# A change to a kernel

A Trainium2 kernel in Tile. Each change is traced through the code before it is run; then its result is given, and at the end why.

## The inputs

From the reference program:

~~~python
D_MODEL = 1024
BATCH = 1
SEQ = 512
DEPTH = 2
DEC_BATCH = 8
DEC_SEQ = 1
PAST_LEN = 1024
PAGE_SIZE = 128
RET_HEADS = 4
RET_DK = 64
RET_DV = 128
RET_CHUNK = 128
ATT_HEADS = 4
KV_HEADS = 2
HEAD_DIM = 64
WINDOW = 128
ATT_BLOCK = 128
CONV_CH = 256
CONV_K = 31
FFN_DIM = 2816
EPS = 1e-6
NEG_INF = -1e30
SPLITS = (RET_HEADS * RET_DK, RET_HEADS * RET_DK, RET_HEADS * RET_DV, RET_HEADS * RET_DV,
          ATT_HEADS * HEAD_DIM, KV_HEADS * HEAD_DIM, KV_HEADS * HEAD_DIM, 2 * CONV_CH)
IN_DIM = sum(SPLITS)
MIX_DIM = RET_HEADS * RET_DV + ATT_HEADS * HEAD_DIM + CONV_CH
kernel_name = 'hymba_style_retention_swa_conformer_step'
_drawn_inputs = setup_inputs
def setup_inputs(seed: int = 0) -> dict:
    key = jax.random.key(seed)
    ks = iter(jax.random.split(key, 32))
    f32 = jnp.float32
    def nrm(shape, scale):
        return jax.random.normal(next(ks), shape, f32) * scale
    def gain(shape):
        return 1.0 + nrm(shape, 0.1)
    swa_buf = min(WINDOW, PAST_LEN)
    return {
        'x_prompt': nrm((BATCH, SEQ, D_MODEL), 1.0),
        'x_sample': nrm((DEC_BATCH, DEC_SEQ, D_MODEL), 1.0),
        'state_ret': nrm((DEPTH, DEC_BATCH, RET_HEADS, RET_DK, RET_DV), 0.5),
        'cache_k_win': nrm((DEPTH, DEC_BATCH, swa_buf, KV_HEADS, HEAD_DIM), 1.0),
        'cache_v_win': nrm((DEPTH, DEC_BATCH, swa_buf, KV_HEADS, HEAD_DIM), 1.0),
        'state_conv': nrm((DEPTH, DEC_BATCH, CONV_K - 1, CONV_CH), 0.5),
        'ffn1_norm': gain((DEPTH, D_MODEL)),
        'ffn1_wg': nrm((DEPTH, D_MODEL, FFN_DIM), D_MODEL ** -0.5),
        'ffn1_wu': nrm((DEPTH, D_MODEL, FFN_DIM), D_MODEL ** -0.5),
        'ffn1_wd': nrm((DEPTH, FFN_DIM, D_MODEL), FFN_DIM ** -0.5),
        'mix_norm': gain((DEPTH, D_MODEL)),
        'w_in': nrm((DEPTH, D_MODEL, IN_DIM), D_MODEL ** -0.5),
        'ret_norm_g': gain((DEPTH, RET_HEADS, RET_DV)),
        'q_norm_g': gain((DEPTH, HEAD_DIM)),
        'k_norm_g': gain((DEPTH, HEAD_DIM)),
        'sinks': nrm((DEPTH, ATT_HEADS), 0.5),
        'conv_w': nrm((DEPTH, CONV_K, CONV_CH), CONV_K ** -0.5),
        'conv_b': nrm((DEPTH, CONV_CH), 0.02),
        'conv_ln_g': gain((DEPTH, CONV_CH)),
        'conv_ln_b': nrm((DEPTH, CONV_CH), 0.02),
        'conv_pw': nrm((DEPTH, CONV_CH, CONV_CH), CONV_CH ** -0.5),
        'w_out': nrm((DEPTH, MIX_DIM, D_MODEL), MIX_DIM ** -0.5),
        'ffn2_norm': gain((DEPTH, D_MODEL)),
        'ffn2_wg': nrm((DEPTH, D_MODEL, FFN_DIM), D_MODEL ** -0.5),
        'ffn2_wu': nrm((DEPTH, D_MODEL, FFN_DIM), D_MODEL ** -0.5),
        'ffn2_wd': nrm((DEPTH, FFN_DIM, D_MODEL), FFN_DIM ** -0.5),
    }
def setup_inputs(seed=0):
    import zlib
    import numpy as np
    out = dict(_drawn_inputs(seed))
    spreads = {}
    factors = {'q_norm_g': 3.873, 'sinks': 8.0, 'conv_b': 3.648, 'conv_ln_b': 7.222}
    for name, (base, spread) in spreads.items():
        noise = np.random.default_rng([zlib.crc32(name.encode()), seed]).standard_normal(out[name].shape)
        drawn = base * np.exp(spread * noise) if base else spread * noise
        out[name] = __import__('jax').numpy.asarray(drawn.astype(out[name].dtype))
    for name, factor in factors.items():
        out[name] = (out[name] * factor).astype(out[name].dtype)
    return out
~~~

## The kernel

This version passes the check below. Parts that the changes do not touch are left out, as marked.

~~~python
import math
from contextlib import ExitStack
import numpy as np
import concourse.bass as bass
import concourse.tile as tile
from concourse import mybir
from concourse._compat import with_exitstack
F32 = mybir.dt.float32
F32R = mybir.dt.float32r
AF = mybir.ActivationFunctionType
ALU = mybir.AluOpType
AX = mybir.AxisListType
DEPTH, D, SEQ, NB = 2, 1024, 512, 8
KD = D // 128
NT = SEQ + NB
HN = NT // 2
FFN = 2816
NF = FFN // 128
PAIRED = (5, 6, 7, 9, 10, 11, 13, 14, 15, 17, 18, 20, 21)
GROUPS = ((0, 8, True), (8, 16, True), (16, 22, False))
JP = 4
CK = 31
EPS = 1e-6
UNIT = 2 * NT
CT = 8
PC = JP * 128
PRODUCTS = ("a11", "s1", "s2", "a12", "s3", "s4", "a22")
LNEXP, SILU = "natural_log_exp_and_others", "silu_and_others"
P_OFF, P_COLS = {}, 0
for _n, _w in (
    ("ffn1_norm", KD), ("mix_norm", KD), ("ffn2_norm", KD), ("ret_g", 4), ("q_g", 1), ("k_g", 1),
    ("sinks", 4), ("sink32", 1), ("conv_w", 2 * CK), ("conv_b", 2), ("ln_g", 2), ("ln_b", 2),
):
    P_OFF[_n] = P_COLS
    P_COLS += _w
C_OFF, C_COLS = {}, 0
for _n, _w in (
    ("ident", 128), ("kdec", 4), ("cd", 2), ("gs", 2), ("bias", 1024), ("decT", 512), ("qdec", 256), ("bias32", 128),
    ("blk64", 128),
):
    C_OFF[_n] = C_COLS
    C_COLS += _w
C_MIX = C_OFF["bias"]
def shape_constants():
    c = np.zeros((128, C_COLS), np.float64)
    def put(name, a):
        a = np.asarray(a, np.float64)
        a = a.reshape(a.shape[0], -1)
        c[: a.shape[0], C_OFF[name] : C_OFF[name] + a.shape[1]] = a
    h = np.arange(4)
    lg = np.log1p(-np.exp2(-5.0 - h))
    slope = np.exp2(-2.0 * (h + 1.0))
    p = np.arange(128)
    put("ident", np.eye(128))
    j, i = p[:, None, None], p[None, None, :]
    put("decT", np.where(i >= j, 0.125 * np.exp(-lg[None, [0, 2, 1, 3], None] * (j + 1)), 0.0))
    head = 2 * np.arange(2)[None, :] + (p // 64)[:, None]
    put("qdec", np.exp(lg[head][:, :, None] * (i + 1)))
    put("kdec", 0.125 * np.exp(lg[None, :] * (127 - p[:, None])))
    put("cd", np.exp(lg[head] * 128))
    put("gs", np.exp(lg[head]))
    dist = p[:, None, None] + 128 - np.arange(256)[None, None, :]
    put("bias", np.where((dist >= 0) & (dist < 128), -slope[None, :, None] * dist, -1e30))
    r = np.arange(32)
    put("bias32", -slope[r // 8][:, None] * ((128 - p) % 128)[None, :])
    put("blk64", ((p // 64)[:, None] == (p // 64)[None, :]) / 64.0)
    return c.astype(np.float32)
ORDER = """
CG0 al nrm h nrm pw l nrm pw h nrm l nrm CG0 rd RK0 CG0 CA0 h RK0 l CA1 CA0 h CG0 t l t t t CG1 t h t l t t t t CA1 t
RV1 h CG1 t CG1 l t t t t RV2 h t t RV1 l t t t t RV3 t RV1 h t RV2 l t t t t t RK1 h l t RV3 RV2 t ts ts RV1 RK1 t h
l RV2 RV1 RK1 RK1 RV2 RQ0 RK1 CG1 t t t t RQ0 t t h t l t t t t RQ1 RV3 RV0 h RQ1 qr l t t t t t RG0 t h t RV0 l t t t
RG0 t t RV0 AQ0 h t RG0 l t t t t AQ1 h AQ0 l t t RV0 h RV3 AQ1 RV3 RV0 t ri2 t AQ1 rv ri0 rv AQ1 RK0 cv ri0 AQ0 AQ0
rl AK0 AQ1 cv ri2 AQ1 rs0 cv RK0 rs0 AQ1 l h rs1 AV0 l rs1 AK0 AK0 RG1 h AK0 AV0 l AV0 rm RG1 h RG1 l AQ0 rm rm cv AQ0
RG2 AQ0 cv qs cv RG3 h RG2 cv l RG2 cv h RG3 AV0 RG3 cv AV0 RK0 kv cv kv cv kv AK0 l AK0 ri2 AK0 AK0 ri0 ri2 s1 ri0 n0
n2 s1 n1 n0 n3 s0 n3 n2 s0 n0 n1 n0 s3 s1 g0 n2 s1 n1 n2 g0 s1 n1 g2 n3 g1 s1 g1 g0 n3 g3 s0 s1 sa s2 g2 s3 g1 g3 s3
s1 s1 g2 g3 s0 s0 s1 sa a0 s3 s3 s2 a1 sa a0 s2 sa a2 a1 h s2 s2 l s3 a2 a3 s3 sa s3 a3 h sa s0 l s3 sa s0 s3 s0 sa s0
s2 a4 s0 s2 a5 a4 a6 a5 sa h s2 a6 a7 s2 s2 b0 l h l b1 b0 b0 b1 b0 b0 b2 h b0 b1 b1 b2 b1 b2 b1 b2 b3 l b4 h b3 b3 l
b2 b3 b5 b4 b3 b2 b4 b3 b4 b6 h b5 b5 l b4 b5 b7 a7 b6 b5 b4 b5 b6 b6 b7 b6 b7 b6 b7 b7 b7
""".split()
START = "x0 h0 x1 s0 s1 h1 x2 x3 s2 h2 x4 s3 x5 s4 h3 x6 s5 x7 s6 s7 c2".split()
OUT = dict(a=("R0", "R1", "R2", "R3"), b=("A0", "A1", "C0", "C1"))
def ffn_steps():
    steps = [("hidden", f) for f in range(NF)]
    for n, g in reversed(list(enumerate(GROUPS))):
        steps.insert(min(g[1] + 1, NF), ("down", n))
    return steps
def ffn_tiles(first, gate, up):
    return [(o, k) for k in range(KD) for o in (gate, up)] if first else [(o, k) for o in (gate, up) for k in range(KD)]
def streams():
    w_in = [n for i, n in enumerate(ORDER) if len(n) == 3 and n[:2].isupper() and n not in ORDER[:i]]
    w_out = [(r, int(n[1])) for i, n in enumerate(ORDER) if n[0] in OUT and n[1:].isdigit() and n not in ORDER[:i] for r in OUT[n[0]]]
    return w_in, w_out
MIX_CHUNKS = (len(streams()[0]) * KD + len(streams()[1])) // CT
RAW = 4
@with_exitstack
def step_kernel(ctx: ExitStack, tc: tile.TileContext, io: dict):
    nc = tc.nc
    def pool(name, bufs, **kw):
        return ctx.enter_context(tc.tile_pool(name=name, bufs=bufs, **kw))
    const = pool("const", 1)
    wraw = pool("wraw", RAW)
    wspl = pool("wspl", 3)
    units = pool("units", 22)
    work = pool("work", 6)
    small = pool("small", 1)
    psum = pool("psum", 4, space=bass.MemoryType.PSUM)
    dram = pool("dram", 2, space=bass.MemoryType.DRAM)
    x = const.tile([128, KD, NT], F32, name="x")
    xh = const.tile([128, KD, NT], F32R, name="xh")
    xl = const.tile([128, KD, NT], F32R, name="xl")
    acc = const.tile([128, NT], F32, name="acc")
    R = const.tile([128, NT], F32, name="R")
    Rd = const.tile([128, 2, NT], F32, name="Rd")
    par = const.tile([128, DEPTH, P_COLS], F32, name="par")
    cc = const.tile([128, C_MIX], F32, name="cc")
    mixc = []
    epst = const.tile([128, 1], F32, name="epst")
    ones = {}
    def cst(name, *shape):
        n = int(np.prod(shape))
        c = C_OFF[name]
        if c < C_MIX:
            a = cc[:, c : c + n]
        else:
            c -= C_MIX
            a = mixc[c // 1024][:, c % 1024 : c % 1024 + n]
        if len(shape) == 2:
            a = a.rearrange("p (a b) -> p a b", a=shape[0])
        return a
    def prm(l, name, i=0, n=1):
        o = P_OFF[name] + i
        return par[:, l, o : o + n]
    ident = cst("ident", 128)
    def v2(t):
        return t.rearrange("p (a b) -> p a b", a=2)
    def unit(dt=F32):
        return units.tile([128, UNIT], dt, tag="m", name="m")
    def load_mix_constants():
        mixc[:] = [unit() for _ in range(2)]
        for t, a in zip(mixc, io["cm"]):
            nc.gpsimd.dma_start(t[:, :1024], a)
    def wt(name, n=NT, dt=F32, bufs=None):
        return work.tile([128, n], dt, tag="t", name=name)
    def ptile():
        return psum.tile([128, 2, 512], F32, tag="o", name="o")
    NCH = io["w"].shape[0]
    seq, slot = [], [0]
    def add_chunks(n):
        for _ in range(n):
            seq.append(("chunk", chunk[0]))
            slot.append(slot[-1] + 2)
            chunk[0] += 1
    def add_products(n):
        for _ in range(n):
            for name in PRODUCTS:
                seq.append((name, chunk[0]))
                slot.append(slot[-1] + 1)
            chunk[0] += 2
    chunk = [0]
    for _ in range(DEPTH):
        for part in range(3):
            if part == 1:
                add_chunks(MIX_CHUNKS)
                continue
            for step, n in ffn_steps():
                if step == "hidden" and n in PAIRED:
                    add_products(1)
                elif step == "hidden":
                    add_chunks(2 * KD // CT)
                elif GROUPS[n][2]:
                    add_products(KD // 2)
# ... lines 172 to 175 left out
    at, nxt, loaded, pending = [0, 0], [0], [0], []
    def load(dma=True):
        while loaded[0] < NCH and (loaded[0] < RAW or loaded[0] - RAW in done):
            i = loaded[0]
            loaded[0] += 1
            raw[i] = wraw.tile([128, CT * 128], F32, tag="w", name="w")
            if dma:
                nc.sync.dma_start(raw[i], io["w"][i])
    def sums(u):
# ... lines 185 to 191 left out
        (a21, a11), (a22, a12) = ((raw[j][:, :PC], raw[j][:, PC:]) for j in (i, i + 1))
        if name == "s1":
            nc.vector.tensor_add(Rd[:, 0, :PC], a21, a22)
        elif name == "s2":
            nc.vector.tensor_sub(a21, a21, a11)
            nc.vector.tensor_add(Rd[:, 1, :PC], a21, a22)
        elif name == "s4":
            nc.vector.tensor_sub(Rd[:, 0, :PC], a12, Rd[:, 1, :PC])
    def source(u):
        name, i = seq[u]
        if name == "chunk":
            return raw[i]
        if name[0] == "a":
            return dict(a11=raw[i][:, PC:], a12=raw[i + 1][:, PC:], a22=raw[i + 1][:, :PC])[name]
        return raw[i][:, :PC] if name == "s3" else Rd[:, int(name == "s2"), :PC]
    def parts_of(u):
        tag = ("wh", "wl")
        if seq[u][0] == "chunk":
            return tuple(wspl.tile([128, CT * 128], F32R, tag=t, name=t) for t in tag)
        t = tag[slot[u] % 2]
        w = wspl.tile([128, CT * 128], F32R, tag=t, name=t)
        return w[:, :PC], w[:, PC:]
    def split_hi():
        u = nxt[0]
        if u < len(seq):
            nxt[0] += 1
            load()
            sums(u)
            spl[u] = parts_of(u)
            nc.scalar.copy(spl[u][0], source(u))
            pending.append(u)
    def split_lo(n=9):
        for u in pending[:n]:
            h, lo = spl[u]
            nc.vector.tensor_sub(lo, source(u), h.bitcast(F32))
            name, i = seq[u]
            if name in ("chunk", "s3", "a22"):
                done.add(i + (name == "a22"))
                load()
        del pending[:n]
    def ahead(u):
        old = len(pending)
        while nxt[0] < len(seq) and slot[nxt[0] + 1] - slot[u] <= 6:
            split_hi()
        if seq[u][0] == "chunk":
            split_lo()
        else:
            split_lo(old)
            sums(nxt[0])
            sums(nxt[0] + 1)
    def next_tile(look=True):
        u, c = at
        if c == 0 and look:
            ahead(u)
        at[:] = (u, c + 1) if c + 1 < CT else (u + 1, 0)
        s = slice(c * 128, (c + 1) * 128)
        return spl[u][0][:, s], spl[u][1][:, s]
# ... lines 249 to 252 left out
        at[0] = u + 1
# ... lines 254 to 262 left out
    def mm3(o, w, vh, vl, first, last):
        for i, (a, b) in enumerate(((w[0], vl), (w[0], vh), (w[1], vh))):
            for s in range(2):
                nc.tensor.matmul(
                    o[:, s, :HN], lhsT=a, rhs=b[:, s * HN : (s + 1) * HN],
                    start=first and i == 0, stop=last and i == 2,
                )
    act = [None]
    def table(name):
        if act[0] != name:
            nc.scalar.preload_act_table_set(name)
            act[0] = name
    def split(h, lo, src):
        nc.scalar.copy(h, src)
        nc.vector.tensor_sub(lo, src, h.bitcast(F32))
    def colsum(o, w, parts):
        for i, v in enumerate(parts):
            for s in range(2):
                nc.tensor.matmul(
                    o[:, s, :HN], lhsT=w, rhs=v[:, s * HN : (s + 1) * HN],
                    start=i == 0, stop=i == len(parts) - 1,
                )
    def run(parts):
        for _ in parts:
            pass
    def rsqrt(out, o):
        m = o[:, :, :HN]
        y0, t = wt("y0"), wt("nt")
        table(LNEXP)
        nc.scalar.activation(v2(y0), m, AF.Ln, bias=epst)
        nc.scalar.activation(y0, y0, AF.Exp, scale=-0.5)
        nc.scalar.activation(t, y0, AF.Square, scale=math.sqrt(0.5))
        yield
        nc.vector.scalar_tensor_tensor(v2(t), m, epst[:, :1], v2(t), op0=ALU.add, op1=ALU.mult)
        nc.vector.scalar_tensor_tensor(out, t, 1.5, y0, op0=ALU.subtract, op1=ALU.mult, reverse0=True)
    def prep(l, gain, k):
# ... lines 299 to 304 left out
        yield
        s = acc if k == 0 else wt("sq")
        nc.scalar.activation(s, x[:, k], AF.Square)
        yield
# ... lines 309 to 311 left out
    def norm():
        ah, al = wt("ah", dt=F32R), wt("al", dt=F32R)
        nc.scalar.copy(ah, acc)
        yield
        nc.vector.tensor_sub(al, acc, ah.bitcast(F32))
        yield
        o = ptile()
        colsum(o, ones[1024], (ah, al))
        yield
        yield from rsqrt(R, o)
        yield
    waiting = []
    def advance():
        while waiting:
            try:
                next(waiting[0])
                return True
            except StopIteration:
                del waiting[0]
    def flush():
        while advance():
            pass
    def gated(t, u):
        table(SILU)
        nc.scalar.activation(t, t, AF.Silu)
        yield
        nc.vector.tensor_mul(u, u, t)
        yield
    def hidden(norm, first):
        og, ou = ptile(), ptile()
        for i, (o, k) in enumerate(ffn_tiles(first, og, ou)):
            mm3(o, next_tile(), xh[:, k], xl[:, k], k == 0, k == KD - 1)
            if i % 2:
                advance()
        if first:
            run(norm)
        t, u = wt("t"), wt("u")
        nc.vector.tensor_mul(v2(t), og[:, :, :HN], v2(R))
        nc.vector.tensor_mul(v2(u), ou[:, :, :HN], v2(R))
        return t, u
    def sums4(u, w):
        (b11, b12), (b21, b22) = ((z[:, :HN], z[:, HN:]) for z in (u, w))
        nc.vector.tensor_sub(b22, b12, b22)
        nc.vector.tensor_sub(b12, b12, b11)
        nc.vector.tensor_sub(b11, b11, b22)
        nc.vector.tensor_sub(b21, b21, b11)
        return u, w
    MEET = dict(a11=(0, 0), a12=(0, 1), s4=(0, 2), s2=(1, 0), s1=(1, 1), a22=(1, 2), s3=(1, 3))
    def meet(b, t):
        return {n: (b, t)[i][c] for n, (i, c) in MEET.items()}
    def halves(h, lo):
        return [tuple(z[:, i * HN : (i + 1) * HN] for z in (h, lo)) for i in range(4)]
    def sum_parts(th, tl, u, w):
        sums4(u, w)
        yield
        for i, src in enumerate((u, w)):
            nc.scalar.copy(th[:, i * NT : (i + 1) * NT], src)
        yield
        for i, src in enumerate((u, w)):
            c = slice(i * NT, (i + 1) * NT)
            nc.vector.tensor_sub(tl[:, c], src, th[:, c].bitcast(F32))
        yield
    def input_sums(l, name, j, xs):
        th, tl = unit(F32R), unit(F32R)
        e, o = 2 * j, 2 * j + 1
        b = [tuple(z[:, k, h * HN : (h + 1) * HN] for z in (xh, xl)) for k, h in ((e, 0), (o, 0), (o, 1))]
        xs.append(meet(b, halves(th, tl)))
        xg = wt("xg"), wt("xg")
        for t, k in zip(xg, (e, o)):
            nc.scalar.activation(t, x[:, k], AF.Copy, scale=prm(l, name, k))
        yield
        yield from sum_parts(th, tl, *xg)
# ... lines 384 to 397 left out
    def two_parts(u, hs):
        h = v2(unit(F32R))
        hs.append((h[:, 0], h[:, 1]))
        nc.scalar.copy(h[:, 0], u)
        yield
        nc.vector.tensor_sub(h[:, 1], u, h[:, 0].bitcast(F32))
        yield
    def seven(blocks, late, last, early=None):
# ... lines 406 to 409 left out
        advance()
        product("s1", m5, blocks, True)
        if early:
            early(m5)
        advance()
        product("s2", c22, blocks, False)
        nc.scalar.copy(c12, c22)
        advance()
        product("a12", c11, blocks, False)
        advance()
        product("s3", c22, blocks, False)
        nc.scalar.copy(c21, c22)
        advance()
# ... lines 423 to 428 left out
    def pair_down(m, blocks):
        def add(half, src, i=0, n=2):
            d = x[:, m + i : m + i + n, half * HN : (half + 1) * HN]
            nc.vector.scalar_tensor_tensor(d, src, 0.5, d, op0=ALU.mult, op1=ALU.add)
        def late(c12, c22, m5):
            add(1, c22.unsqueeze(1), 1, 1)
            add(1, c12.unsqueeze(1), 0, 1)
            add(1, m5.unsqueeze(1).to_broadcast([128, 2, HN]))
        seven(blocks, late, lambda one: add(0, one[:, :, :HN]))
    def pair_hidden(blocks):
        t, u, v = wt("t"), wt("u"), wt("v")[:, :HN]
        def late(c12, c22, m5):
            for d, c in ((t, c12), (u, c22)):
                nc.vector.tensor_add(d[:, HN:], c, v)
                nc.vector.tensor_mul(d[:, HN:], d[:, HN:], R[:, HN:])
        def last(one):
            for i, d in enumerate((t, u)):
                nc.vector.tensor_mul(d[:, :HN], one[:, i, :HN], R[:, :HN])
        seven(blocks, late, last, lambda m5: nc.scalar.copy(v, m5))
        return t, u
# ... lines 449 to 482 left out
    def mix(l, after):
        ret, att, conv = {}, {}, {}
        rk = small.tile([128, 20], F32, tag="rt", name="rt")
        rt, kdr = rk[:, :4], rk[:, 4:].rearrange("p (c h) -> p c h", c=4)
        su = small.tile([128, 80], F32, tag="su", name="su")
        vs, ks = su[:, :32].rearrange("p (h b) -> p h b", h=4), su[:, 32:48].rearrange("p (a b) -> p a b", a=2)
        qs = su[:, 48:80].rearrange("p (a b e) -> p a b e", a=2, e=2)
        nc.gpsimd.memset(qs, 0.0)
        pw = (const.tile([128, 512], F32R, tag="pwh", name="pwh"), const.tile([128, 512], F32R, tag="pwl", name="pwl"))
        pwr = wt("pwr")[:, :512]
        nc.sync.dma_start(pwr, io["pw"][l])
        def two(t):
            return t[:, :UNIT].rearrange("p (c t) -> p c t", c=2)
        def get(d, key, make):
            if key not in d:
                d[key] = make()
            return d[key]
        def in_tile():
            o = ptile()
            for k in range(KD):
                mm3(o, next_tile(False), xh[:, k], xl[:, k], k == 0, k == KD - 1)
            return o
        def turn(o, src, n=4):
            for c in range(n):
                nc.tensor.transpose(o[:, 0, c * 128 : (c + 1) * 128], src[:, c * 128 : (c + 1) * 128], ident)
        def pw_split():
            if l == 0:
                nc.vector.tensor_copy(ones[64], cst("blk64", 128))
            nc.scalar.copy(pw[0], pwr)
            yield
            nc.vector.tensor_sub(pw[1], pwr, pw[0].bitcast(F32))
            yield
        def decayed():
            for a in range(2):
                nc.vector.tensor_mul(
                    Rd[:, a, :SEQ].rearrange("p (c t) -> p c t", c=4), R[:, :SEQ].rearrange("p (c t) -> p c t", c=4),
                    cst("qdec", 2, 128)[:, a].unsqueeze(1).to_broadcast([128, 4, 128]),
                )
                nc.vector.tensor_copy(Rd[:, a, SEQ:], R[:, SEQ:])
            yield
        def token_scales():
            o = ptile()
            for c in range(4):
                nc.tensor.transpose(
                    o[:, 0, 32 * c : 32 * c + 32], R[:32, c * 128 : (c + 1) * 128], ident[:32, :32]
                )
            yield
            nc.vector.tensor_copy(rt, o[:, 0, :128].rearrange("p (c r) -> p c r", c=4)[:, :, 0])
            nc.vector.tensor_mul(
                kdr, rt.unsqueeze(2).to_broadcast([128, 4, 4]), cst("kdec", 4).unsqueeze(1).to_broadcast([128, 4, 4])
            )
            yield
        def conv_a(c):
            o = in_tile()
            yield
            if c == 0:
                conv["y"] = two(unit())
            u = unit()
            ub = u[:, : 30 + SEQ]
            flat = u[:, 30 + SEQ : 30 + SEQ + NB * CK]
            us = flat.rearrange("p (b t) -> p b t", b=NB)
            nc.gpsimd.memset(ub[:, :30], 0.0)
            nc.sync.dma_start(flat, io["s_conv"][l, c])
            a = wt("ca")
            nc.vector.scalar_tensor_tensor(v2(a), o[:, :, :HN], 0.5, v2(R), op0=ALU.mult, op1=ALU.mult)
            conv[c] = a, ub, us, flat
            yield
        def conv_g(c):
            o = in_tile()
            yield
            g = wt("cg")
            nc.vector.tensor_mul(v2(g), o[:, :, :HN], v2(R))
            yield
            table(SILU)
            nc.scalar.activation(g, g, AF.Tanh, scale=0.5)
            yield
            a, ub, us, flat = conv[c]
            nc.vector.scalar_tensor_tensor(ub[:, 30:], g[:, :SEQ], 1.0, a[:, :SEQ], op0=ALU.add, op1=ALU.mult)
            nc.vector.scalar_tensor_tensor(us[:, :, 30], g[:, SEQ:], 1.0, a[:, SEQ:], op0=ALU.add, op1=ALU.mult)
            nc.gpsimd.dma_start(io["o_convp"][l, c], ub[:, SEQ:])
            nc.gpsimd.dma_start(io["o_convs"][l, c], flat)
            yield
        def conv_taps():
            for c in range(2):
                y = conv["y"][:, c]
                ub, us = conv[c][1:3]
                bias = prm(l, "conv_b", c)
                for j in range(CK):
                    w = prm(l, "conv_w", c * CK + j)
                    if j == 0:
                        nc.vector.tensor_scalar(y[:, :SEQ], ub[:, :SEQ], w, bias, op0=ALU.mult, op1=ALU.add)
                    else:
                        nc.vector.scalar_tensor_tensor(
                            y[:, :SEQ], ub[:, j : j + SEQ], w, y[:, :SEQ], op0=ALU.mult, op1=ALU.add
                        )
                    yield
                t = wt("cs")[:, : NB * CK].rearrange("p (b t) -> p b t", b=NB)
                w = prm(l, "conv_w", c * CK, CK).unsqueeze(1).to_broadcast([128, NB, CK])
                nc.vector.tensor_mul(t, us, w)
                nc.vector.reduce_sum(y[:, SEQ:], t, axis=AX.X)
                nc.vector.tensor_scalar(y[:, SEQ:], y[:, SEQ:], bias, None, op0=ALU.add)
                yield
        def conv_rest():
            y = conv["y"]
            o = ptile()
            colsum(o, ones[256], [y[:, 0], y[:, 1]])
            yield
            yc = two(unit())
            for c in range(2):
                nc.vector.tensor_sub(v2(yc[:, c]), v2(y[:, c]), o[:, :, :HN])
            yield
            nc.scalar.activation(y, yc, AF.Square)
            yield
            o = ptile()
            colsum(o, ones[256], [y[:, 0], y[:, 1]])
            yield
            r = wt("lnr")
            yield from rsqrt(r, o)
            for c in range(2):
                nc.vector.tensor_mul(y[:, c], yc[:, c], r)
            yield
            hi, lo = two(unit(F32R)), two(unit(F32R))
            table(SILU)
            for c in range(2):
                nc.scalar.activation(
                    y[:, c], y[:, c], AF.Silu, scale=prm(l, "ln_g", c), bias=prm(l, "ln_b", c)
                )
                nc.scalar.copy(hi[:, c], y[:, c])
            yield
            for c in range(2):
                nc.vector.tensor_sub(lo[:, c], y[:, c], hi[:, c].bitcast(F32))
            yield
            os = []
            for m in range(2):
                o = ptile()
                os.append(o)
                for k in range(2):
                    s = slice(k * 256 + m * 128, k * 256 + m * 128 + 128)
                    mm3(o, (pw[0][:, s], pw[1][:, s]), hi[:, k], lo[:, k], k == 0, k == 1)
            yield
            hl = two(unit(F32R)), two(unit(F32R))
            for m, o in enumerate(os):
                nc.scalar.copy(v2(hl[0][:, m]), o[:, :, :HN])
            yield
            for m, o in enumerate(os):
                nc.vector.tensor_sub(v2(hl[1][:, m]), o[:, :, :HN], v2(hl[0][:, m]).bitcast(F32))
            conv["o"] = hl
            yield
        def att_load():
            for n in "kv":
                att[n + "flat"] = t = unit()[:, :1024]
                att[n + "new"] = t.rearrange("p (b j) -> p b j", b=NB)
                nc.sync.dma_start(t, io["c_" + n][l])
            m = att["m"] = unit()
            att["vtk"] = m[:, :512].rearrange("p (c d) -> p c d", c=4)
            nc.gpsimd.memset(m[:, 512:768], 0.0)
            yield
        def att_qk(g):
            o = in_tile()
            yield
            a = wt("az")
            nc.vector.tensor_mul(v2(a), o[:, :, :HN], v2(R))
            yield
            s, hl = wt("asq"), two(unit(F32R))
            nc.scalar.activation(s, a, AF.Square)
            nc.scalar.copy(hl[:, 0], s)
            yield
            nc.vector.tensor_sub(hl[:, 1], s, hl[:, 0].bitcast(F32))
            yield
            o = ptile()
            colsum(o, ones[64], (hl[:, 0], hl[:, 1]))
            yield
            r = wt("ar")
            yield from rsqrt(r, o)
            if g is not None:
                q = get(att, "q", lambda: two(unit()))[:, g]
                nc.vector.scalar_tensor_tensor(q, a, qg8[:, l : l + 1], r, op0=ALU.mult, op1=ALU.mult)
                yield
                return
            kT = att["k"] = unit()[:, :NT]
            nc.vector.scalar_tensor_tensor(kT, a, prm(l, "k_g"), r, op0=ALU.mult, op1=ALU.mult)
            yield
            nc.scalar.copy(att["knew"][:, :, 0], kT[:, SEQ:])
            nc.gpsimd.dma_start(io["o_kp"][l], kT[:, SEQ - 128 : SEQ])
            nc.gpsimd.dma_start(io["o_ks"][l], att["kflat"])
            yield
        def att_v():
            o = in_tile()
            yield
            av = unit()[:, :NT]
            nc.scalar.copy(v2(av), o[:, :, :HN])
            yield
            nc.vector.tensor_mul(av[:, SEQ:], av[:, SEQ:], R[:, SEQ:])
            yield
            o = ptile()
            turn(o, av)
            nc.tensor.transpose(o[:NB, 1, :128], av[:, SEQ:], ident)
            yield
            for c in range(4):
                nc.scalar.activation(
                    att["vtk"][:, c], o[:, 0, c * 128 : (c + 1) * 128], AF.Copy, scale=rt[:, c : c + 1]
                )
            nc.gpsimd.dma_start(io["o_vp"][l], att["vtk"][:, 3])
            vs = small.tile([NB, 128], F32, tag="vs", name="vs")
            nc.scalar.copy(vs, o[:NB, 1, :128])
# ... lines 688 to 690 left out
        def att_out():
            return get(att, "o", lambda: (two(unit(F32R)), two(unit(F32R))))
        def neg_max(out, scores, bias, nsink, ng):
            nc.vector.tensor_tensor_reduce(
                out, scores, bias, scale=-1.0, scalar=nsink, op0=ALU.add, op1=ALU.min, accum_out=ng
            )
        def att_prompt(n):
            nh = 1 if n == 0 else 2
            nk, c0 = 128 * nh, max(n - 1, 0)
            st = small.tile([128, 16], F32, tag=f"st{n % 2}", name="st")
            ng, den, es = (st[:, 4 * i : 4 * i + 4] for i in range(3))
            o = ptile()
            sc = o.rearrange("p a (b s) -> p (a b) s", b=2)
            for h in range(4):
                v, g = h // 2, h % 2
                s = slice(64 * v, 64 * v + 64)
                nc.tensor.matmul(
                    sc[:, h, :nk], lhsT=att["q"][s, g, n * 128 : (n + 1) * 128],
                    rhs=att["k"][s, c0 * 128 : c0 * 128 + nk], start=True, stop=True,
                )
            yield
            P = unit()[:, : 4 * nk].rearrange("p (h s) -> p h s", h=4)
# ... lines 713 to 737 left out
            PT = unit()
# ... lines 739 to 741 left out
            for g in range(2):
                for v in range(2):
                    for s in range(nh):
                        i = (2 * v + g) * nh + s
                        nc.tensor.matmul(
                            o[64 * v : 64 * v + 64, 0, g * 128 : (g + 1) * 128],
                            lhsT=att["vtk"][:, c0 + s, 64 * v : 64 * v + 64], rhs=PT[:, i * 128 : (i + 1) * 128],
                            start=s == 0, stop=s == nh - 1,
                        )
# ... lines 751 to 757 left out
        def att_sample_q():
            qsm = att["m"][:, 512:768]
            for h in range(4):
                v, g = h // 2, h % 2
                s = slice(64 * v, 64 * v + 64)
                nc.scalar.copy(qsm[s, h * 8 : h * 8 + 232 : 33], att["q"][s, g, SEQ:])
            yield
        def att_sample():
            st = small.tile([32, 4], F32, tag="st32", name="st32")
            ng, den, es = (st[:, i : i + 1] for i in range(3))
            p32 = small.tile([32, 128], F32, tag="p32", name="p32")
# ... lines 769 to 826 left out
        def ret_v(h):
            o = in_tile()
            yield
            vT = wt("vT")
            nc.scalar.copy(v2(vT), o[:, :, :HN])
            yield
            nc.vector.tensor_mul(vs[:, h], vT[:, SEQ:], R[:, SEQ:])
            yield
            o = ptile()
            turn(o, vT)
            yield
            vtk = get(
                ret, "vtk", lambda: [unit()[:, :1024].rearrange("p (c h v) -> p c h v", c=2, h=4) for _ in range(2)]
            )
            for c in range(4):
                nc.scalar.activation(
                    vtk[c // 2][:, c % 2, h], o[:, 0, c * 128 : (c + 1) * 128], AF.Copy, scale=rt[:, c : c + 1]
                )
            yield
        def ret_vs():
            o = ptile()
            nc.tensor.transpose(o[:32, 0, :128], vs.rearrange("p h b -> p (h b)"), ident)
            yield
            vst = small.tile([32, 128], F32, tag="p32", name="vst")
            nc.scalar.copy(vst, o[:32, 0, :128])
            sc = ret["sc"] = dram.tile([32, 128], F32, tag="sc", name="sc")
            nc.gpsimd.dma_start(sc, vst)
            yield
        def ret_load():
            ret["sflat"] = [unit()[:, :1024] for _ in range(2)]
            ret["s0"] = [t.rearrange("p (b v) -> p b v", b=NB) for t in ret["sflat"]]
            ret["vb"] = [unit()[:, :1024].rearrange("p (b v) -> p b v", b=NB) for _ in range(2)]
            for a in range(2):
                nc.sync.dma_start(ret["sflat"][a], io["s_ret"][l, a])
                for e in range(2):
                    h, s = 2 * a + e, slice(64 * e, 64 * e + 64)
                    nc.gpsimd.dma_start(
                        ret["vb"][a][s], ret["sc"][8 * h : 8 * h + 8].partition_broadcast(64)
                    )
            yield
        def ret_state(a):
            s0, vb = ret["s0"][a], ret["vb"][a]
            kb = ks[:, a].unsqueeze(2).to_broadcast([128, NB, 128])
            nc.vector.scalar_tensor_tensor(vb, vb, 0.125, kb, op0=ALU.mult, op1=ALU.mult)
            yield
            nc.vector.scalar_tensor_tensor(s0, s0, cst("gs", 2)[:, a : a + 1], vb, op0=ALU.mult, op1=ALU.add)
            nc.gpsimd.dma_start(io["o_rets"][l, a], ret["sflat"][a])
            yield
        def ret_kv():
            kv = [ptile() for _ in range(2)]
            for c in range(4):
                for h in range(4):
                    a, e = divmod(h, 2)
                    nc.tensor.matmul(
                        kv[c // 2][64 * e : 64 * e + 64, c % 2, a * 128 : (a + 1) * 128],
                        lhsT=ret["ktk"][:, c, 64 * h : 64 * h + 64], rhs=ret["vtk"][c // 2][:, c % 2, h],
                        start=True, stop=True,
                    )
            yield
            S = ret["S"] = unit()[:, :1024].rearrange("p (c a v) -> p c a v", c=4, a=2)
            nc.scalar.copy(S[:, 0], kv[0][:, 0, :256].rearrange("p (a v) -> p a v", a=2))
            yield
            for c in range(1, 4):
                for a in range(2):
                    nc.vector.scalar_tensor_tensor(
                        S[:, c, a], S[:, c - 1, a], cst("cd", 2)[:, a : a + 1],
                        kv[c // 2][:, c % 2, a * 128 : (a + 1) * 128], op0=ALU.mult, op1=ALU.add,
                    )
            for e in range(2):
                nc.gpsimd.dma_start(
                    io["o_retp"][l].rearrange("(a e) d v -> e d a v", e=2)[e], S[64 * e : 64 * e + 64, 3]
                )
            yield
        def ret_q(a):
            o = in_tile()
            yield
            q = get(ret, "q", lambda: two(unit()))[:, a]
            nc.vector.tensor_mul(v2(q), o[:, :, :HN], v2(Rd[:, a]))
            yield
        def ret_sample_q():
            for e in range(2):
                s = slice(64 * e, 64 * e + 64)
                nc.scalar.copy(qs[s, :, :, e], ret["q"][s, :, SEQ:])
            yield
        def ret_prompt(c0):
            o = ptile()
            sc = o.rearrange("p e (i a t) -> p e i a t", i=2, a=2)
            for i in range(2):
                t = slice((c0 + i) * 128, (c0 + i + 1) * 128)
                for h in range(4):
                    a, e = divmod(h, 2)
                    s = slice(64 * e, 64 * e + 64)
                    nc.tensor.matmul(
                        sc[:, e, i, a], lhsT=ret["kT"][s, a, t], rhs=ret["q"][s, a, t], start=True, stop=True
                    )
            yield
            au = unit()[:, :1024].rearrange("p (i e a t) -> p i e a t", i=2, e=2, a=2)
            for i in range(2):
                nc.vector.scalar_tensor_tensor(
                    au[:, i], sc[:, :, i], rt[:, c0 + i : c0 + i + 1],
                    cst("decT", 512).rearrange("p (e a t) -> p e a t", e=2, a=2), op0=ALU.mult, op1=ALU.mult,
                )
            yield
            o = ptile()
            oo = o.rearrange("p e (i a t) -> p e i a t", i=2, a=2)
            for i in range(2):
                c = c0 + i
                for a in range(2):
                    for e in range(2):
                        nc.tensor.matmul(
                            oo[:, e, i, a], lhsT=ret["vtk"][c // 2][:, c % 2, 2 * a + e], rhs=au[:, i, e, a],
                            start=i == 0 and a == 0, stop=c == 0, skip_group_check=True,
                        )
            for i in range(2):
                c = c0 + i
                t = slice(c * 128, (c + 1) * 128)
                for a in range(2):
                    for e in range(2):
                        s = slice(64 * e, 64 * e + 64)
                        if c:
                            nc.tensor.matmul(
                                oo[:, e, i, a], lhsT=ret["S"][s, c - 1, a], rhs=ret["q"][s, a, t],
                                start=False, stop=True, skip_group_check=True,
                            )
            yield
            for a in range(2):
                t = ret_o(a)[:, :, c0 * 128 : (c0 + 2) * 128]
                nc.scalar.copy(t.rearrange("p e (i t) -> p e i t", i=2), oo[:, :, :, a])
            yield
        def ret_o(a):
            return get(ret, ("oT", a), lambda: two(unit()))
        def ret_sample():
            o = ptile()
            for a in range(2):
                for b in range(NB):
                    i = a * 16 + 2 * b
                    nc.tensor.matmul(
                        o[:, 0, i : i + 2], lhsT=ret["s0"][a][:, b], rhs=qs[:, a, b], start=True, stop=True
                    )
                yield
            for a in range(2):
                nc.scalar.copy(
                    ret_o(a)[:, :, SEQ:], o[:, 0, 16 * a : 16 * a + 16].rearrange("p (b e) -> p e b", e=2)
                )
            yield
        def ret_norm(h):
            oT = ret_o(h // 2)[:, h % 2]
            s = wt("rsq")
            nc.scalar.activation(s, oT, AF.Square)
            yield
            o = ptile()
            colsum(o, ones[128], [s])
            yield
            r = wt("rr")
            yield from rsqrt(r, o)
            nc.vector.scalar_tensor_tensor(oT, oT, prm(l, "ret_g", h), r, op0=ALU.mult, op1=ALU.mult)
            yield
        def ret_gate(h):
            o = in_tile()
            yield
            sg = get(ret, ("g", h // 2), lambda: two(unit()))[:, h % 2]
            nc.vector.tensor_mul(v2(sg), o[:, :, :HN], v2(R))
            yield
            table(SILU)
            nc.scalar.activation(sg, sg, AF.Silu)
            yield
        def ret_out(h):
            sg, oT = ret["g", h // 2][:, h % 2], ret_o(h // 2)[:, h % 2]
            nc.vector.tensor_mul(sg, sg, oT)
            yield
            hi, lo = ret["hl", h] = xh[:, h], xl[:, h]
            nc.scalar.copy(hi, sg)
            yield
            nc.vector.tensor_sub(lo, sg, hi.bitcast(F32))
            yield
        def row_input(name):
            j = int(name[1])
            if name[0] == "R":
                return ret["hl", j]
            h_, l_ = (att if name[0] == "A" else conv)["o"]
            return h_[:, j], l_[:, j]
        def out(names, m, last):
            o = ptile()
            for i, n in enumerate(names):
                mm3(o, next_tile(False), *row_input(n), i == 0, i == len(names) - 1)
            yield
            nc.vector.tensor_add(v2(x[:, m]), v2(x[:, m]), o[:, :, :HN])
            yield
            if last:
                yield from after(m)
        def chunk_hi():
            while True:
                split_hi()
                yield
        def chunk_lo():
            while True:
                split_lo(1)
                yield
        steps = dict(
            h=chunk_hi(), l=chunk_lo(), nrm=norm(), pw=pw_split(), rd=decayed(), ts=token_scales(), t=conv_taps(),
            cv=conv_rest(), al=att_load(), AK0=att_qk(None), AV0=att_v(), qs=att_sample_q(), qr=ret_sample_q(), sa=att_sample(),
            rv=ret_vs(), rl=ret_load(), kv=ret_kv(), rm=ret_sample(), ri0=ret_prompt(0), ri2=ret_prompt(2),
        )
        for i in range(KD):
            steps.update({n + str(i): out(rows, i, n == max(OUT)) for n, rows in OUT.items()})
        for i in range(4):
            steps.update({
                f"RV{i}": ret_v(i), f"RG{i}": ret_gate(i), f"n{i}": ret_norm(i), f"g{i}": ret_out(i),
                f"s{i}": att_prompt(i),
            })
        for i in range(2):
            steps.update({
                f"CA{i}": conv_a(i), f"CG{i}": conv_g(i), f"AQ{i}": att_qk(i), f"RK{i}": ret_k(i),
                f"RQ{i}": ret_q(i), f"rs{i}": ret_state(i),
            })
        for name in ORDER:
            next(steps[name])
    ctx.enter_context(tc.manual_schedule())
    nc.vector.memset(epst, EPS)
    nc.scalar.dma_start(par, io["par"])
    load(False)
    spl[0], spl[1] = parts_of(0), parts_of(1)
    nxt[0] = 2
    done.update((0, 1))
    def load_x(a, b):
        nc.sync.dma_start(x[:, a:b], io["x"][a:b].rearrange("k p t -> p k t"))
    def half(f, i):
        s = slice(i % 2 * 512, i % 2 * 512 + 512)
        f(i // 2, s)
    def half_load(i, s):
        nc.sync.dma_start(raw[i][:, s], io["w"][i][:, s])
    def half_split(i, s):
        split(spl[i][0][:, s], spl[i][1][:, s], raw[i][:, s])
    load_x(0, 1)
    half(half_load, 0)
    load_x(1, 2)
    half(half_load, 1)
    load_x(2, 4)
    half(half_load, 2)
    load_x(4, 6)
    half(half_load, 3)
    load_x(6, 8)
    nc.sync.dma_start(raw[2], io["w"][2])
    nc.sync.dma_start(cc, io["cc"])
    nc.sync.dma_start(raw[3], io["w"][3])
    onef = wt("onef")[:, :128]
    nc.vector.memset(onef, 1.0 / 1024)
    ones[1024] = const.tile([128, 128], F32R, tag="one1024", name="one1024")
    nc.vector.tensor_copy(ones[1024], onef)
    ones[64] = const.tile([128, 128], F32R, tag="one64", name="one64")
    for n in (256, 128):
        ones[n] = const.tile([128, 128], F32, tag=f"one{n}", name=f"one{n}")
        nc.vector.memset(ones[n], 1.0 / n)
    nsink = const.tile([128, DEPTH, 5], F32, name="nsink")
    nc.vector.tensor_scalar(nsink, par[:, :, P_OFF["sinks"] : P_OFF["sinks"] + 5], -1.0, None, op0=ALU.mult)
    qg8 = const.tile([128, DEPTH], F32, name="qg8")
    for l in range(DEPTH):
        nc.vector.tensor_scalar(qg8[:, l : l + 1], prm(l, "q_g"), 0.125, None, op0=ALU.mult)
    table(LNEXP)
    parts = [prep(0, "ffn1_norm", k) for k in range(KD)]
    for step in START:
        if step[0] == "h":
            half(half_split, int(step[1]))
        elif step[0] == "c":
            split_hi()
            split_lo()
        elif step[0] == "x":
            next(parts[int(step[1])])
            next(parts[int(step[1])])
        else:
            run(parts[int(step[1])])
    first_norm = norm()
    next(first_norm)
    next(first_norm)
    def store(m):
        nc.sync.dma_start(io["y"][m], x[:, m])
        yield
    for l in range(DEPTH):
        ffn(l, "ffn1_norm", norm() if l else first_norm, lambda m: prep(l, "mix_norm", m))
        mix(l, lambda m: prep(l, "ffn2_norm", m))
        if l + 1 < DEPTH:
            ffn(l, "ffn2_norm", norm(), lambda m: prep(l + 1, "ffn1_norm", m))
        else:
            ffn(l, "ffn2_norm", norm(), store)
def host_arrays(i):
    f = {n: np.asarray(a) for n, a in i.items()}
    c = np.ascontiguousarray
    a = {}
    tok = np.concatenate([f["x_prompt"][0], f["x_sample"][:, 0]], axis=0)
    a["x"] = c(tok.T).reshape(KD, 128, NT)
    def cols(w):
        n, k, m = w.shape
        return w.reshape(n, k // 128, 128, m // 128, 128).transpose(0, 3, 2, 1, 4)
    gu = [np.stack([cols(f[f"ffn{j}_wg"]), cols(f[f"ffn{j}_wu"])], axis=2) for j in (1, 2)]
    for t in gu:
# ... lines 1122 to 1143 left out
    w = f["w_in"]
    rq, rk, rv, rg, aq, ak, av, ca, cg = np.split(w, [256, 512, 1024, 1536, 1792, 1920, 2048, 2304], axis=2)
    aq = aq.reshape(DEPTH, D, 2, 2, 64).transpose(0, 1, 3, 2, 4).reshape(DEPTH, D, 256)
    by = dict(RQ=rq, RK=rk, RV=rv, RG=rg, AQ=aq, AK=ak, AV=av, CA=ca, CG=cg)
    w = np.concatenate([by[n[:2]][:, :, int(n[2]) * 128 : int(n[2]) * 128 + 128] for n in w_in], axis=2)
    w_in = cols(w).reshape(DEPTH, -1, 128, 1024)
    w = f["w_out"]
    att = w[:, 512:768].reshape(DEPTH, 2, 2, 64, D).transpose(0, 2, 1, 3, 4).reshape(DEPTH, 256, D)
    row = {f"R{h}": w[:, h * 128 : h * 128 + 128] for h in range(4)}
    row.update({f"A{g}": att[:, g * 128 : g * 128 + 128] for g in range(2)})
    row.update({f"C{g}": w[:, 768 + g * 128 : 896 + g * 128] for g in range(2)})
    w_out = np.stack([row[r].reshape(DEPTH, 128, KD, 128)[:, :, m] for r, m in w_out], axis=1)
    w_out = w_out.reshape(DEPTH, -1, CT, 128, 128).transpose(0, 1, 3, 2, 4).reshape(DEPTH, -1, 128, 1024)
    a["w"] = np.concatenate([ffn[0], w_in, w_out, ffn[1]], axis=1).reshape(-1, 128, 1024)
    a["pw"] = c(f["conv_pw"].reshape(DEPTH, 2, 128, 256).transpose(0, 2, 1, 3)).reshape(DEPTH, 128, 512)
    def feat(v):
        return v.reshape(DEPTH, -1, 128).transpose(2, 0, 1)
    def rows(v, n):
        return np.broadcast_to(v[None], (128, DEPTH, n))
    sink32 = np.tile(np.repeat(f["sinks"], 8, axis=1), (1, 4)).T[:, :, None]
    par = dict(
        ffn1_norm=feat(f["ffn1_norm"]), mix_norm=feat(f["mix_norm"]), ffn2_norm=feat(f["ffn2_norm"]),
        ret_g=f["ret_norm_g"].transpose(2, 0, 1),
        q_g=np.tile(f["q_norm_g"], (1, 2)).T[:, :, None], k_g=np.tile(f["k_norm_g"], (1, 2)).T[:, :, None],
        sinks=rows(f["sinks"], 4), sink32=sink32,
        conv_w=f["conv_w"].reshape(DEPTH, CK, 2, 128).transpose(3, 0, 2, 1).reshape(128, DEPTH, 2 * CK),
        conv_b=feat(f["conv_b"]), ln_g=feat(f["conv_ln_g"]), ln_b=feat(f["conv_ln_b"]),
# ... lines 1171 to 1178 left out
    a["c_v"] = f["cache_v_win"].reshape(DEPTH, NB, 128, 128).transpose(0, 2, 1, 3).reshape(DEPTH, 128, 1024)
    return {n: c(v) for n, v in a.items()}
OUTS = dict(
    y=(KD, 128, NT), o_retp=(DEPTH, 4, 64, 128), o_rets=(DEPTH, 2, 128, 1024), o_kp=(DEPTH, 128, 128),
# ... lines 1183 to 1185 left out
def kernel(**inputs):
# ... lines 1187 to 1191 left out
    for n, a in arrays.items():
        io[n] = nc.dram_tensor(f"in_{n}", a.shape, mybir.dt.from_np(a.dtype), kind="ExternalInput").ap()
    for n, s in OUTS.items():
        io[n] = nc.dram_tensor(f"out_{n}", s, F32, kind="ExternalOutput").ap()
    with tile.TileContext(nc) as tc:
        step_kernel(tc, io)
    r = _run(nc, [{f"in_{n}": a for n, a in arrays.items()}], core_ids=[0])
    o = {n: np.asarray(r.results[0][f"out_{n}"]) for n in OUTS}
    y = o["y"].reshape(D, NT).T
# ... lines 1201 to 1217 left out
~~~

## The check

Each version is built for the chip and then run in the instruction-level simulator with its race detector on. The run must end, and the outputs must be finite and agree with the reference within bounds. A version can fail by a data race, a semaphore race, a deadlock, NaN or inf, wrong values, a read of memory that it has not written, or a refusal by the build. The simulator fills memory that was never written with NaN and refuses most reads of bytes that still belong to an earlier tile. Tile gives a tile its slot at its first write; tiles of one tag take their slots in the order in which the code first writes them, while other ready work may be reordered; a deadlock over slots is found when the kernel is built.

## Change 1, to the kernel above

~~~diff
--- before.py
+++ after.py
@@ -67,18 +67,19 @@
     return c.astype(np.float32)
 ORDER = """
 CG0 al nrm h nrm pw l nrm pw h nrm l nrm CG0 rd RK0 CG0 CA0 h RK0 l CA1 CA0 h CG0 t l t t t CG1 t h t l t t t t CA1 t
-RV1 h CG1 t CG1 l t t t t RV2 h t t RV1 l t t t t RV3 t RV1 h t RV2 l t t t t t RK1 h l t RV3 RV2 t ts ts RV1 RK1 t h
-l RV2 RV1 RK1 RK1 RV2 RQ0 RK1 CG1 t t t t RQ0 t t h t l t t t t RQ1 RV3 RV0 h RQ1 qr l t t t t t RG0 t h t RV0 l t t t
-RG0 t t RV0 AQ0 h t RG0 l t t t t AQ1 h AQ0 l t t RV0 h RV3 AQ1 RV3 RV0 t ri2 t AQ1 rv ri0 rv AQ1 RK0 cv ri0 AQ0 AQ0
-rl AK0 AQ1 cv ri2 AQ1 rs0 cv RK0 rs0 AQ1 l h rs1 AV0 l rs1 AK0 AK0 RG1 h AK0 AV0 l AV0 rm RG1 h RG1 l AQ0 rm rm cv AQ0
-RG2 AQ0 cv qs cv RG3 h RG2 cv l RG2 cv h RG3 AV0 RG3 cv AV0 RK0 kv cv kv cv kv AK0 l AK0 ri2 AK0 AK0 ri0 ri2 s1 ri0 n0
-n2 s1 n1 n0 n3 s0 n3 n2 s0 n0 n1 n0 s3 s1 g0 n2 s1 n1 n2 g0 s1 n1 g2 n3 g1 s1 g1 g0 n3 g3 s0 s1 sa s2 g2 s3 g1 g3 s3
-s1 s1 g2 g3 s0 s0 s1 sa a0 s3 s3 s2 a1 sa a0 s2 sa a2 a1 h s2 s2 l s3 a2 a3 s3 sa s3 a3 h sa s0 l s3 sa s0 s3 s0 sa s0
-s2 a4 s0 s2 a5 a4 a6 a5 sa h s2 a6 a7 s2 s2 b0 l h l b1 b0 b0 b1 b0 b0 b2 h b0 b1 b1 b2 b1 b2 b1 b2 b3 l b4 h b3 b3 l
-b2 b3 b5 b4 b3 b2 b4 b3 b4 b6 h b5 b5 l b4 b5 b7 a7 b6 b5 b4 b5 b6 b6 b7 b6 b7 b6 b7 b7 b7
+RV1 h CG1 t CG1 l t t t t RV2 h t t RV1 l t t t t RV3 t RV1 h t RV2 l t t t t t RK1 h l t RV3 RV2 t ts ts RV1 RK1 t h l
+RV2 RV1 RK1 RK1 RV2 RQ0 RK1 CG1 t t t t RQ0 t t h t l t t t t RQ1 RV3 RV0 h RQ1 qr l t t t t t RG0 t h t RV0 l t t t
+RG0 t t RV0 AQ0 h t RG0 l t t t t AQ1 h AQ0 l t t RV0 h RV3 AQ1 RV3 RV0 t ri2 t AQ1 rv ri0 rv AQ1 RK0 cv ri0 AQ0 AQ0 rl
+AK0 AQ1 cv ri2 AQ1 rs0 cv RK0 rs0 AQ1 l h rs1 AV0 l rs1 AK0 AK0 RG1 h AK0 AV0 l AV0 rm RG1 h RG1 l AQ0 rm rm cv AQ0 RG2
+AQ0 cv qs cv RG3 h RG2 cv l RG2 cv h RG3 AV0 RG3 cv AV0 RK0 kv cv kv cv kv AK0 l AK0 ri2 AK0 AK0 ri0 ri2 s1 c0 ri0 n0
+n2 s1 n1 n0 c0 n3 s0 n3 n2 s0 n0 n1 n0 s3 c1 c2 c1 c3 h c2 c4 c3 l c4 s1 g0 n2 s1 n1 n2 g0 s1 n1 g2 n3 g1 s1 g1 g0 n3
+g3 s0 s1 sa c5 c6 c5 c7 h c6 c7 s2 l g2 s3 g1 g3 s3 s1 s1 g2 g3 s0 s0 s1 sa a0 s3 s3 s2 a1 h sa a0 s2 l sa a2 a1 s2 s2
+s3 a2 a3 h s3 sa s3 l a3 sa s0 s3 sa s0 s3 s0 sa s0 s2 a4 s0 s2 a5 h a4 a6 a5 l sa s2 a6 a7 h s2 s2 b0 l b1 b0 b0 b1 b0
+b0 b2 b0 b1 b1 b2 b1 b2 b1 b2 b3 h b4 b3 b3 l b2 b3 b5 b4 b3 b2 b4 b3 b4 b6 b5 b5 b4 b5 b7 a7 b6 b5 b4 b5 b6 b6 b7 b6
+b7 b6 b7 b7 b7
 """.split()
 START = "x0 h0 x1 s0 s1 h1 x2 x3 s2 h2 x4 s3 x5 s4 h3 x6 s5 x7 s6 s7 c2".split()
-OUT = dict(a=("R0", "R1", "R2", "R3"), b=("A0", "A1", "C0", "C1"))
+OUT = dict(a=("R0", "R1", "R2", "R3"), b=("A0", "A1"), c=("C0", "C1"))
 def ffn_steps():
     steps = [("hidden", f) for f in range(NF)]
     for n, g in reversed(list(enumerate(GROUPS))):
@@ -584,17 +585,21 @@
                 yield
         def conv_rest():
             y = conv["y"]
-            o = ptile()
-            colsum(o, ones[256], [y[:, 0], y[:, 1]])
+            ys = wt("ys")
+            nc.vector.tensor_add(ys, y[:, 0], y[:, 1])
+            o = ptile()
+            colsum(o, ones[256], [ys])
             yield
             yc = two(unit())
             for c in range(2):
                 nc.vector.tensor_sub(v2(yc[:, c]), v2(y[:, c]), o[:, :, :HN])
             yield
             nc.scalar.activation(y, yc, AF.Square)
-            yield
-            o = ptile()
-            colsum(o, ones[256], [y[:, 0], y[:, 1]])
+            ys = wt("ys")
+            nc.vector.tensor_add(ys, y[:, 0], y[:, 1])
+            yield
+            o = ptile()
+            colsum(o, ones[256], [ys])
             yield
             r = wt("lnr")
             yield from rsqrt(r, o)
@@ -1028,7 +1033,7 @@
             rv=ret_vs(), rl=ret_load(), kv=ret_kv(), rm=ret_sample(), ri0=ret_prompt(0), ri2=ret_prompt(2),
         )
         for i in range(KD):
-            steps.update({n + str(i): out(rows, i, n == max(OUT)) for n, rows in OUT.items()})
+            steps.update({n + str(i): out(rows, i, n == "b") for n, rows in OUT.items()})
         for i in range(4):
             steps.update({
                 f"RV{i}": ret_v(i), f"RG{i}": ret_gate(i), f"n{i}": ret_norm(i), f"g{i}": ret_out(i),
~~~

### Trace

1. The hunks, in order.
 - `ORDER`: same generators, with new steps `c0`..`c7` (two each) and several `h`/`l` moved. Touches tags `wh`/`wl` (3 slots each), `w` (4) and PSUM tag `o` (4 tiles of two banks).
 - `OUT`: `b` shrinks to A0, A1, and new `c` holds C0, C1. This changes the `w_out` tile stream and the host packing.
 - `conv_rest`: two new `wt("ys")` tiles (work tag `t`, 6 slots), two vector adds, and `colsum` over one operand instead of two.
 - `steps.update`: the `last` flag becomes `n == "b"` in place of `max(OUT)`.

2. Is the weight stream still consistent? `streams()` takes first appearances with `n[1:].isdigit()`, so `cv` is excluded. First appearances run c0..c7, a0..a7, b0..b7. Tiles are 8·2 + 8·4 + 8·2 = 64, so with 20 input names `MIX_CHUNKS` = (160 + 64)/8 = 28, as before. The host stacks `row[r]` over the same list. Every input name starts before the first `c0`, so `next_tile(False)` meets chunk 20 with c0–c3, 21 with c4–c7, 22 with a0 a1, and on to 27 with b4–b7. This closes on the shared `streams()`.

3. Do the splits keep pace? The rule `slot[nxt[0] + 1] - slot[u] <= 6` leaves two chunks split ahead when the last FFN step is a chunk (`ffn` is partly left out). So h number n writes chunk n+1 and needs chunk n−2 read. Counting `h` by line of the new string gives 5, 10, 13, 16, 19, 21, 22, 24, 27, 28; `l` also reaches 28.
 - First trip: h1 writes chunk 2 after the FFN's last chunk was read.
 - Middle: h22 stands after `c3`, the last reader of chunk 20. h23 stands after the first `c7`, the last reader of 21.
 - Late: h24 follows `a1`, h25 `a3`, h26 `a5`, h27 `a7`, h28 `b3`.
 - Each `l` precedes its chunk's first use. No `wh`/`wl` cycle.

4. Is `conv["o"]` set before `c0`? `conv_rest` yields after colsum, yc, Square, colsum, inside rsqrt, after the multiply, hi, lo, matmuls, copy, subtract: 11. `cv` appears 11 times before `c0`, the last in `kv cv kv cv kv`. It is set.

5. Are residual adds complete before `after(m)`? Only `b` runs `prep`. Each `c` and `a` has its second step before the same m's second `b` step; the latest is `b7 a7`, where a7's add stands before b7's. The xh rows read by R inputs are overwritten by prep only after the first `a7`. Closed.

6. Are the `ys` operands legal and written? `ys` is fp32 [128, 520], and `ones[256]` is fp32. The vector adds read `y` from SBUF after taps, or after the ScalarE Square, both accesses of a tracked tile. The column sum of y0+y1 equals the former accumulation up to rounding. Matmul flags become start and stop on the single operand. Values hold.

7. Does `ys` overfill tag `t`? ys1 is written and read in `cv` step 1. ys2 lives from step 3 to step 4. Between them AQ1's step 7 writes `ar`: live then are AQ0's `az`, AQ1's `az`, `y0`, `nt`, ys2 and `ar`, six of six. The next step frees four. `ret_k` is left out, so a work tile of its own there cannot be excluded, but nothing printed exceeds six.

8. PSUM tag `o`: four tiles. Lifetimes from printed lines:
 - `out`: step 1 (matmuls) to step 2 (`tensor_add` into x).
 - `ret_norm`: colsum in step 2, last read in step 4, because `rsqrt` reads `m` again after its `yield` in `scalar_tensor_tensor(v2(t), m, ...)`.
 - `ret_prompt`: oo from step 3 to 4.
 - `att_prompt`: scores from step 1; the reader is in left-out lines, at step 2 at the earliest.

9. Running the tail of line 6 and line 7. After the third `kv` nothing of conv or kv remains. AK0, ri2 and ri0 come and go; after `s1 c0 ri0` the live set is {s1, c0}. Taking scores as read in step 2:
 - `s1`(2): {c0}. `n0`(2): {c0, n0}. `c0`(2): {n0}.
 - `s0`(1), `n3`(2), `n2`(2): {n0, s0, n3, n2}, four.
 - `s0`(2) frees one; `n1`(2): {n0, n3, n2, n1}, four.
 - `n0`(4): three. `s3`(1): {n3, n2, n1, s3}, four.
 - `c1`(1): a fifth tile is wanted. `c2`(1): a sixth, before `c1`'s second step.

10. Could one of those four be free already? n1, n2 and n3 have each made two of four steps; their next tokens come after `c4 s1 g0`: `n2`, then `n1`, and `n3` after `g2`. `s3`'s second token is on line 8, after `g2`. None is read out before `c1`. In the old string the tokens there were `s3 s1 g0 n2 s1 n1 n2`, with s1 at steps 3 and 4, so the count stood at four without a new claim.

11. Does the wait close a cycle? The c1 matmul needs a slot from n2 (4), n1 (4), n3 (4) or s3 (2). In written order, c1's `tensor_add` on VectorE, which needs that matmul, stands before n2's and n1's final `scalar_tensor_tensor` on the same engine. If VectorE keeps that order, the add cannot be passed: TensorE waits for VectorE's later read, and VectorE waits for TensorE. The kernel calls `tc.manual_schedule()`, which points to code order being kept. If ready work were still pulled ahead, the n reads depend on nothing from c1 and the cycle would dissolve; nothing printed settles that.

12. The second cluster, `sa c5 c6 c5 c7 h c6 c7`, has s3's scores held, perhaps one of `sa`, and two c tiles: four if s1's transposes are out. It fits, subject to left-out lines.

13. Weighing: streams, splits, residual order, conv sums and work slots hold on the printed lines. The one fault is five and then six PSUM tiles wanted from four at `s3 c1 c2`, a slot cycle the build would find. The forecast is a deadlock, with reordering past the blocked step the only printed way out.

Verdict before the run: it deadlocks (chance of passing: 29 in 100).

### Result

The version deadlocked.

~~~text
DeadlockException: Deadlock detected!
Tile w_6269 (needed by I-6270, InstDMACopy from kernel.py::184) is waiting for a slot of tag 'w' (without tag= or offset=, a tile's tag is its name) of pool 'wraw' (bufs=4); all of that tag's slots are held by w_5819, w_5838, w_5995, w_6087.
Tile wh_6250 (needed by I-6252, InstTensorCopy from kernel.py::222) is waiting for a slot of tag 'wh' (without tag= or offset=, a tile's tag is its name) of pool 'wspl' (bufs=3); all of that tag's slots are held by wh_5832, wh_5982, wh_6000.
Tile o_6210 (needed by I-6211, InstMatmult from kernel.py::267) is waiting for a slot of tag 'o' (without tag= or offset=, a tile's tag is its name) of pool 'psum' (bufs=4); all of that tag's slots are held by o_6180, o_6183, o_6198, o_6205.
If the tiles on a line above must be live at the same time, raise bufs= for their tag or give some of them another tag.
  line 1201, in kernel: with tile.TileContext(nc) as tc:
~~~

## Trying a fix

Steps 9 to 11 found it: I-6211 is `c1`'s first matmul, and o_6180, o_6183, o_6198 and o_6205 are the tiles of `n3`, `n2`, `n1` and `s3`. The wh_6250 and w_6269 lines follow from it, being the `h` and `l` behind `c1`.

~~~diff
--- before.py
+++ after.py
@@ -73,6 +73,6 @@
 AK0 AQ1 cv ri2 AQ1 rs0 cv RK0 rs0 AQ1 l h rs1 AV0 l rs1 AK0 AK0 RG1 h AK0 AV0 l AV0 rm RG1 h RG1 l AQ0 rm rm cv AQ0 RG2
 AQ0 cv qs cv RG3 h RG2 cv l RG2 cv h RG3 AV0 RG3 cv AV0 RK0 kv cv kv cv kv AK0 l AK0 ri2 AK0 AK0 ri0 ri2 s1 c0 ri0 n0
-n2 s1 n1 n0 c0 n3 s0 n3 n2 s0 n0 n1 n0 s3 c1 c2 c1 c3 h c2 c4 c3 l c4 s1 g0 n2 s1 n1 n2 g0 s1 n1 g2 n3 g1 s1 g1 g0 n3
-g3 s0 s1 sa c5 c6 c5 c7 h c6 c7 s2 l g2 s3 g1 g3 s3 s1 s1 g2 g3 s0 s0 s1 sa a0 s3 s3 s2 a1 h sa a0 s2 l sa a2 a1 s2 s2
+n2 s1 n1 n0 c0 n3 s0 n3 n2 s0 n0 n1 n0 c1 c1 c2 c2 c3 h c3 c4 l c4 s3 s1 g0 n2 s1 n1 n2 g0 s1 n1 g2 n3 g1 s1 g1 g0 n3
+g3 s0 s1 sa c5 c5 c6 c6 c7 h c7 s2 l g2 s3 g1 g3 s3 s1 s1 g2 g3 s0 s0 s1 sa a0 s3 s3 s2 a1 h sa a0 s2 l sa a2 a1 s2 s2
 s3 a2 a3 h s3 sa s3 l a3 sa s0 s3 sa s0 s3 s0 sa s0 s2 a4 s0 s2 a5 h a4 a6 a5 l sa s2 a6 a7 h s2 s2 b0 l b1 b0 b0 b1 b0
 b0 b2 b0 b1 b1 b2 b1 b2 b1 b2 b3 h b4 b3 b3 l b2 b3 b5 b4 b3 b2 b4 b3 b4 b6 b5 b5 b4 b5 b7 a7 b6 b5 b4 b5 b6 b6 b7 b6
~~~

Before `s3`, three PSUM tiles are held; `c1` to `c4` now use the fourth one at a time and return it before `s3` claims it. `c5` to `c7` do likewise where the passing order let `s2` claim one, so left-out tiles fit too. Each `h` still follows the last reader of its slot, `c3` or `c7`. Remaining risk: a later fault in the moved `h` and `l` tokens or in rounding, which the deadlock could have hidden. Chance of passing: 88 in 100.

The patched version passed the check.

The run confirms that no slot cycle is left and that the values hold; the patched version was not run on a chip. The patch cures the fault. No run tested the `c5` to `c7` edit alone. That three tiles are held before `s3` rests on left-out score reads. "Each `h`" fits the two moved ones; later ones follow `a1` or `b3`, for instance. Placing the pairs after `n2`'s fourth step is an alternative.

## Why change 1 failed

The message shows a tile of tag `o` waiting while all four slots are held. The written order adds that the reads that would free them come later than the waiting write, and that `n2`'s and `n1`'s stand behind `c1`'s `tensor_add` on VectorE, which needs that write. `ret_norm` holds its tile until its fourth step, because `rsqrt` reads `m` again after its `yield`. Before the change `s3 s1 g0 n2` claimed nothing between `s3`'s scores and `n2`'s remaining steps, so the full tag was never asked for a fifth tile there.

On a chip. The build stops while the instructions are being ordered, so no program exists and nothing reaches a chip.

The trace in hindsight. The forecast was right. Steps 9 and 10 decided it, and they hold. The result settles step 11's open doubt, "if ready work were still pulled ahead": nothing dissolved the cycle. Its argument named VectorE alone; the blocked `h` copy also stands before `n2`'s `Ln` on ScalarE.

Step 7 is false in "The next step frees four": AQ1's seventh step itself holds the `q` multiply, the last read of `az` and `ar`.

Steps 8 and 9 assumed that `att_prompt`'s scores are read out in step 2, in left-out lines; the held names agree. Step 12 also rests on left-out lines: its order was never run past the first cluster, and the patched version pairs `c5 c5 c6 c6`, so its claim of a fit stays untested.

To carry over. When generator steps are inserted into a hand-written order, count the live tiles of the shared PSUM tag at each first write, releasing a tile only at its last access, including reads after a `yield` inside a helper such as `rsqrt`.
